# A change to a kernel

A Trainium2 kernel in raw Bass. Each change is traced through the code before it is run; then its result is given, and at the end why.

## The inputs

From the reference program:

~~~python
D_MODEL = 1024
BATCH = 1
SEQ = 512
DEPTH = 1
A_HEADS = 8
A_HEAD_DIM = 64
A_WIDTH = A_HEADS * A_HEAD_DIM
MOBA_BLOCK = 256
MOBA_TOPK = 3
MOBA_QCHUNK = 32
ROPE_THETA = 10000.0
B_HEADS = 4
B_HEAD_DIM = 128
B_WIDTH = B_HEADS * B_HEAD_DIM
MLSTM_CHUNK = 64
CONV_WIDTH = 4
D_FF = ((8 * D_MODEL + 3 * 256 - 1) // (3 * 256)) * 256
NORM_EPS = 1e-6
IN_SIZES = [A_WIDTH, A_WIDTH, A_WIDTH,
            2 * B_WIDTH,
            B_WIDTH, B_WIDTH,
            B_HEADS, B_HEADS,
            D_MODEL, D_MODEL]
IN_WIDTH = sum(IN_SIZES)
IN_SPLITS = [int(s) for s in np.cumsum(IN_SIZES)[:-1]]
CHUNK = 64
QBLK = 128
A_QBLK = CHUNK
HEAD_DIM = 64
A_DIM = A_HEADS * HEAD_DIM
IDX_HEADS = 8
IDX_DIM = 64
TOPK_MAX = 256
B_HEADS_2 = 8
B_DIM = B_HEADS_2 * HEAD_DIM
C_HEADS = 4
C_HEAD_DIM = 128
C_DIM = C_HEADS * C_HEAD_DIM
N_MEM = 256
N_BRANCH = 3
D_FF_2 = ((8 * D_MODEL // 3 + 255) // 256) * 256
REL_BUCKETS = 32
REL_MAX_DIST = 128
EPS = 1e-6
N_IN = sum(SPLIT_SIZES)
def setup_inputs(seed=0):
    out = dict(first_inputs(seed))
    for name, value in second_inputs(seed + 1).items():
        if name != "x":
            out[name + "_2"] = value
    return out
def setup_inputs(seed=0):
    import zlib
    import numpy as np
    out = dict(_drawn_inputs(seed))
    spreads = {}
    factors = {'b_igate': 64.0,
     'mlstm_norm_g': 3.429,
     'b_gate_2': 8.0,
     'g_mem_2': 8.0,
     'g_mix_post_2': 3.449,
     'g_ffn_pre_2': 3.342,
     'g_ffn_post_2': 16.196,
     'rel_bias_2': 4.226}
    for name, (base, spread) in spreads.items():
        noise = np.random.default_rng([zlib.crc32(name.encode()), seed]).standard_normal(out[name].shape)
        drawn = base * np.exp(spread * noise) if base else spread * noise
        out[name] = __import__('jax').numpy.asarray(drawn.astype(out[name].dtype))
    for name, factor in factors.items():
        out[name] = (out[name] * factor).astype(out[name].dtype)
    return out
~~~

## The kernel

This version passes the check below. Parts that the changes do not touch are left out, as marked.

~~~python
from contextlib import ExitStack, contextmanager
import numpy as np
import concourse.bass as bass
from concourse import mybir
from concourse.alu_op_type import AluOpType as ALU
F32 = mybir.dt.float32
F32R = mybir.dt.float32r
BF16 = mybir.dt.bfloat16
ACT = mybir.ActivationFunctionType
AX = mybir.AxisListType
P = 128
T = 512
QT = T // P
DM = 1024
KT = DM // P
# ... lines 16 to 18 left out
NHA, DA = 8, 64
# ... lines 20 to 27 left out
R = 3
AHEAD = R - 1
STAGES = [
    ("mk", 4), ("mv", 4), ("gif", 1), ("qkb", 8), ("vb", 4), ("ob", 4), ("va", 4), ("qa", 4), ("ka", 4),
    ("merge1", 24), ("out1", 8), ("ffn1", 44), ("down1a", 11), ("down1b", 11),
    ("iq", 4), ("ikw", 1), ("cq", 4), ("bv", 4), ("bq", 4), ("bk", 4), ("av", 4), ("aq", 4), ("ak", 4),
    ("merge2", 36), ("out2", 8), ("ffn2", 44), ("down2a", 11), ("down2b", 11),
]
FIRST = {}
# ... lines 37 to 40 left out
VEC = {}
_c = 0
for _name, _n in [("mem", KT), ("mix", KT), ("ffn", KT), ("fin", KT), ("mix2", KT), ("post2", KT), ("ffn2", KT),
                  ("fpost2", KT), ("bg", 3 * KT), ("conv", 4 * KT), ("mg", NHB), ("bi", 1), ("bf", 1)]:
    VEC[_name] = _c
    _c += _n
NVEC = _c
# ... lines 48 to 55 left out
class Tally:
    def __init__(self, eng, sem):
        self.eng, self.sem, self.base, self.local = eng, sem, 0, 0
    def value(self):
        return self.base + self.local
# ... lines 61 to 63 left out
    def step(self, ins):
        self.mark(ins)
        self.eng.wait_ge(self.sem, self.value())
# ... lines 67 to 69 left out
def repeat(eng, n, body):
    starts = [t.value() for t, _ in body]
    with eng.Fori(0, n) as i:
        for (t, per), s in zip(body, starts):
            t.base, t.local = i * per + s, 0
        yield i
    for (t, per), s in zip(body, starts):
        assert t.local == per, (t.sem, t.local, per)
        t.base, t.local = s + n * per, 0
def build(nc, stream, xT, memT, vecs, tabs, relb, outT):
    with ExitStack() as ctx, ExitStack() as work:
# ... lines 81 to 92 left out
        w_hi = fixed("w_hi", [P, R, DM], F32R)
        w_lo = fixed("w_lo", [P, R, DM], F32R)
# ... lines 95 to 104 left out
        vec = fixed("vec", [P, NVEC], F32)
# ... lines 106 to 114 left out
        before = kept[:, TAB["before"]:TAB["before"] + P]
# ... lines 116 to 118 left out
        tmp = [ar(f"tmp{i}", [P, T], F32, 98 + 2 * i) for i in range(6)]
# ... lines 120 to 131 left out
        sob = ar("sob", [P, 4, T], F32, 48)
        m1_hi = ar("m1_hi", [P, KT, T], F32R, 56)
        m1_lo = ar("m1_lo", [P, KT, T], F32R, 72)
# ... lines 135 to 164 left out
        bias = ar("bias", [P, NHA, T], F32, 82)
        st = [ar(f"st{i}", [P, T], F32, 64 + 2 * i) for i in range(4)]
        m2_hi = ar("m2_hi", [P, KT, T], F32R, 82)
        m2_lo = ar("m2_lo", [P, KT, T], F32R, 64)
# ... lines 169 to 175 left out
        ps = ctx.enter_context(nc.psum_tensor("ps", [P, 8, T], F32))
# ... lines 177 to 181 left out
        w_used = sem("w_used")
        bank_free = [sem(f"bank_free{b}") for b in range(8)]
        loads = {n: sem(f"ld_{n}") for n in ("x", "mem", "vec", "kept", "masks", "rope", "bias_in", "g1", "g2", "bias", "ikdup")}
        dve_step = sem("dve_step")
        act_step = sem("act_step")
# ... lines 187 to 189 left out
        def named(n):
            if n not in nsem:
                nsem[n] = sem(n)
            return nsem[n]
# ... lines 194 to 196 left out
        PER_NORM = {"sq": KT, "add": KT - 1, "acc": 1, "ms": 1, "rs": 1}
        def of_norm(name, kind, value):
            before_it = NORMS.index(name) * PER_NORM[kind] if kind in PER_NORM else SPLITS.index(name) * KT
            return named("norm_" + kind), before_it + value
# ... lines 201 to 207 left out
        def transposed_out(eng, own, name, steps, keys, s):
# ... lines 209 to 213 left out
            dst, src = tmp[2 + s % 2][:, 0:nk], ps[:, 4 + s % 2, 0:nk]
            if s % 2 == 0:
                own.step(eng.activation(dst, src, ACT.Copy))
            else:
                own.step(eng.tensor_copy(dst, src))
            eng.sem_inc(bank_free[4 + s % 2], 1)
            eng.sem_inc(named(f"{name}_pt{s % 2}"), 1)
        @block.sync
        def _(sp):
            sp.dma_start(mem_in[:], memT).then_inc(loads["mem"], 16)
            sp.dma_start(vec[:], vecs).then_inc(loads["vec"], 16)
# ... lines 225 to 235 left out
            with sp.Fori(1, UNITS // R) as i:
                for s in range(R):
                    sp.wait_ge(lo_ready, i * R + (s - R + 1))
                    sp.dma_start(w_raw[:, s], stream[bass.ds(i * R + s, 1)].rearrange("a p n -> (a p) n"))\
# ... lines 240 to 248 left out
        def _(pool):
            with pool.Fori(0, UNITS // R) as i:
                for s in range(R):
                    pool.wait_ge(hi_ready, i * R + (s + 1))
                    pool.tensor_tensor(w_lo[:, s], w_raw[:, s], w_hi[:, s].bitcast(F32), ALU.subtract)\
                        .then_inc(lo_ready, 1)
            for t in range(UNITS // R * R, UNITS):
                pool.wait_ge(hi_ready, t + 1)
                pool.tensor_tensor(w_lo[:, t % R], w_raw[:, t % R], w_hi[:, t % R].bitcast(F32), ALU.subtract)\
                    .then_inc(lo_ready, 1)
        @block.tensor
        def _(pe):
            uses = [Tally(pe, bank_free[b]) for b in range(8)]
            mine = Tally(pe, pe_step)
            def acquire(b):
                v = uses[b].value()
                if not (isinstance(v, int) and v == 0):
                    pe.wait_ge(bank_free[b], v)
                uses[b].use()
            def split_mm(out, wh, wl, xh, xl, start, stop):
                pe.matmul(out, wh, xh, start=start, stop=False)
                pe.matmul(out, wh, xl, start=False, stop=False)
                return pe.matmul(out, wl, xh, start=False, stop=stop)
            def tile_unit(t, slot, b, xh, xl, n=T, ready=None):
                pe.wait_ge(lo_ready, t + 1)
                acquire(b)
                for k in range(KT):
# ... lines 276 to 278 left out
                    m = split_mm(ps[:, b, 0:n], w_hi[:, slot, c], w_lo[:, slot, c], xh[:, k], xl[:, k],
                                 k == 0, k == KT - 1)
                m.then_inc(w_used, 1)
            def token_unit(t, j, banks, xh, xl, ready=None):
                pe.wait_ge(lo_ready, t + 1)
                for k2 in range(2):
                    for i, b in enumerate(banks):
                        if j == 0 and k2 == 0:
                            acquire(b)
                        k = 2 * j + k2
                        m = split_mm(ps[:, b, :], xh[:, k, i * P:i * P + P], xl[:, k, i * P:i * P + P],
                                     w_hi[:, t % R, k2 * T:k2 * T + T], w_lo[:, t % R, k2 * T:k2 * T + T],
                                     k == 0, k == KT - 1)
                m.then_inc(w_used, 1)
# ... lines 293 to 302 stand in the diff
                u = FIRST[name]
                for j in range(n):
                    tile_unit(u + j, (u + j) % R, j % 2, xh, xl, cols, ready if j == 0 else None)
            def tokens(name, banks, xh, xl):
                for j in range(4):
                    token_unit(FIRST[name] + j, j, banks, xh, xl)
            def tiles_loop(name, n, xh, xl, ready=None):
                u, turn = FIRST[name], 2 * R
                for j in range(turn):
                    tile_unit(u + j, (u + j) % R, j % 2, xh, xl, T, ready if j == 0 else None)
                turns = n // turn
                if turns > 1:
                    with repeat(pe, turns - 1, [(uses[0], turn // 2), (uses[1], turn // 2)]) as i:
                        for j in range(turn):
                            tile_unit(i * turn + (u + turn + j), (u + j) % R, j % 2, xh, xl)
                for j in range(turns * turn, n):
                    tile_unit(u + j, (u + j) % R, j % 2, xh, xl)
            def down(name, banks):
                u = FIRST[name]
                def unit(t, slot, xh, xl, first=False, last=False):
                    pe.wait_ge(lo_ready, t + 1)
                    for k2 in range(2):
                        for n, b in enumerate(banks):
                            if first and k2 == 0:
                                acquire(b)
                            c = slice(k2 * T + n * P, k2 * T + n * P + P)
                            m = split_mm(ps[:, b, :], w_hi[:, slot, c], w_lo[:, slot, c], xh(k2), xl(k2),
# ... lines 330 to 332 left out
                    m.then_inc(w_used, 1)
# ... lines 334 to 336 left out
                with pe.Fori(0, 3) as i:
                    for j in range(R):
                        def dyn(side, j=j):
                            return lambda k2: side[:, bass.ds(i * (2 * R) + (2 * (1 + j) + k2), 1)]\
# ... lines 341 to 343 left out
            def norm(name, n):
                acquire(2)
                pe.wait_ge(*of_norm(name, "acc", 1))
                pe.matmul(ps[:, 2, 0:n], ones, tmp_acc(name), start=True, stop=True).then_inc(named("norm_ms"), 1)
            def softmax_attention(name, steps, tile_of, head_q, head_k, keys, values, extra, out_of, opens, ready):
# ... lines 349 to 351 left out
                for i in range(n + 2):
                    if i < n:
                        h, t = steps[i]
                        b = 2 + i % 2
                        acquire(b)
# ... lines 357 to 359 left out
                        for j, (c0, c1, add) in enumerate(adds):
                            m = pe.matmul(ps[:, b, c0:c1], identb[:, :], add, start=False, stop=j == len(adds) - 1)
                        m.then_inc(named(name + "_s"), 1)
                    if 1 <= i <= n:
# ... lines 364 to 366 left out
                        acquire(b)
# ... lines 368 to 372 left out
                    if i >= 2:
                        s = i - 2
                        h, t = steps[s]
                        if opens(h, t):
                            acquire(out_of(h)[0])
# ... lines 378 to 397 left out
            acquire(4)
            acquire(5)
# ... lines 400 to 413 left out
            for j in range(9):
# ... lines 415 to 417 left out
                if j >= 1:
                    b = 6 + (j - 1) % 2
                    pe.wait_ge(named("rope_in"), j)
                    acquire(b)
# ... lines 422 to 424 left out
            acquire(2)
# ... lines 426 to 429 left out
            for h in range(NHB):
                acquire(7)
                pe.matmul(ps[:, 7, :], sel[:, h * P:h * P + P], rows[:, 5, :], start=True, stop=True)\
                  .then_inc(named("bc_negm"), 1)
                acquire(6)
                pe.matmul(ps[:, 6, :], sel[:, h * P:h * P + P], rows[:, 6, :], start=True, stop=True)\
                  .then_inc(named("bc_negmt"), 1)
                for i in range(QT + 1):
                    if i < QT:
                        b = 2 + i % 2
                        acquire(b)
                        if h == 0 and i == 0:
                            pe.wait_ge(named("qkb_done"), 8)
# ... lines 443 to 445 left out
                    if i >= 1:
                        j = i - 1
                        if j == 0:
                            acquire(4)
                            acquire(5)
# ... lines 451 to 453 left out
                        pe.matmul(ps[:, 5, j * P:T], ones, x, start=j == 0, stop=j == QT - 1)\
                          .then_inc(named("ml_nd"), 1)
                pe.wait_ge(named("ml_sq"), h + 1)
                acquire(6)
                pe.matmul(ps[:, 6, :], ones, tmp[1][:, :], start=True, stop=True).then_inc(named("ml_ms"), 1)
            softmax_attention(
                "moba", A_STEPS, None, hq(qa), hk(ka), KEYS, lambda h, kb: va[:, kb, h * DA:h * DA + DA],
                lambda t: [(t * P, t * P + P, maska[:, :])], pair_rows, lambda h, t: h % 2 == 0 and t == 0,
                [(consts, 3), (named("rope_done"), 8), (named("va_copied"), 4)])
# ... lines 463 to 469 stand in the diff
                        tile_unit(t, slot, (j % 3) % 2, u_hi, u_lo)
                    else:
                        up_unit(t, slot, *((ya_hi, ya_lo) if kind == "a" else (yb_hi, yb_lo)))
            tiles_loop("out1", 8, m1_hi, m1_lo, ready=named("m1_lo_done"))
            norm("n_ffn", T)
            tiles_loop("ffn1", 44, u_hi, u_lo, ready=("n_ffn", "lo"))
            pe.wait_ge(named("ffn1_a"), FT)
            down("down1a", [2, 3, 4, 5])
            down("down1b", [6, 7, 0, 1])
# ... lines 479 to 483 left out
            acquire(6)
# ... lines 485 to 490 left out
            for s, (t, h) in enumerate(I_STEPS):
                b = 2 + s % 4
                acquire(b)
# ... lines 494 to 513 left out
            for s in range(n + 2):
                if s < n:
                    h, i = B_STEPS[s]
                    b = 2 + s % 4
                    acquire(b)
# ... lines 519 to 535 left out
                if s >= 2:
# ... lines 537 to 539 left out
                    if h % 2 == 0 and i == QT - 1:
                        acquire(bo)
                        pe.matmul(ps[:, bo, :], zero_l[:, :], zero_r[:, :], start=True, stop=False,
                                  skip_group_check=True)
                    pe.wait_ge(named("sb_a"), j + 1)
                    pe.matmul(ps[p0:p1, bo, i * P:T], bv[:, i, h * DA:h * DA + DA], tmp[j % 2][:, 0:T - i * P],
                              start=False, stop=h % 2 == 1 and i == 0, skip_group_check=True)\
                      .then_inc(named("sb_av"), 1)
            softmax_attention(
                "dsa", A_STEPS, None, hq(aq), hk(ak), KEYS, lambda h, kb: av[:, kb, h * DA:h * DA + DA],
                lambda t: [(0, KEYS[t], pick[:, MOFF[t]:MOFF[t] + KEYS[t]])], pair_rows,
                lambda h, t: h % 2 == 0 and t == 0,
                [(named("aq_copied"), 4), (named("ak_copied"), 4), (named("av_copied"), 4), (named("picked"), 5)])
            pe.wait_ge(named("dsa_y"), 4)
# ... lines 554 to 560 stand in the diff
                        tile_unit(t, slot, (j % 3) % 2, u_hi, u_lo)
                    else:
                        up_unit(t, slot, *{"a": (y2a_hi, y2a_lo), "b": (y2b_hi, y2b_lo), "c": (y2c_hi, y2c_lo)}[kind])
            tiles_loop("out2", 8, m2_hi, m2_lo, ready=named("m2_lo_done"))
            norm("n_post2", T)
            norm("n_ffn2", T)
            tiles_loop("ffn2", 44, u_hi, u_lo, ready=("n_ffn2", "lo"))
            pe.wait_ge(named("ffn2_a"), FT)
            down("down2a", [2, 3, 4, 5])
            down("down2b", [6, 7, 0, 1])
            norm("n_fpost2", T)
        @block.scalar
        def _(act):
            own = Tally(act, act_step)
            def feed(t, slot, turn):
                act.wait_ge(landed[slot], 16 * turn + 16)
                if not (isinstance(t, int) and t < R):
                    act.wait_ge(w_used, t - (R - 1))
                act.activation(w_hi[:, slot], w_raw[:, slot], ACT.Copy).then_inc(hi_ready, 1)
# ... lines 580 to 589 left out
            def square(name, src, n, k):
                if k == 0:
                    own.step(act.activation(tmp[2][:, 0:n], src(k), ACT.Square))
                    act.sem_inc(named("norm_sq"), 1)
                else:
                    if k >= 3:
                        act.wait_ge(*of_norm(name, "add", k - 2))
                    act.activation(tmp[k % 2][:, 0:n], src(k), ACT.Square).then_inc(named("norm_sq"), 1)
            def root(name, n):
                act.wait_ge(*of_norm(name, "ms", 1))
                own.step(act.activation(tmp[3][:, 0:n], ps[:, 2, 0:n], ACT.Ln, scale=1.0 / DM, bias=small[:, 8:9]))
                act.sem_inc(bank_free[2], 1)
                act.activation(tmp[3][:, 0:n], tmp[3][:, 0:n], ACT.Exp, scale=-0.5).then_inc(named("norm_rs"), 1)
            def norm_hi(name, dst, n):
                for k in range(KT):
                    act.wait_ge(*of_norm(name, "u", k + 1))
                    act.activation(dst[:, k], tmp[4 + k % 2][:, 0:n], ACT.Copy).then_inc(named("norm_hi"), 1)
            def copies(name, n, dst, off=0, scale=1.0, cols=T, func=ACT.Copy):
                for j in range(n):
                    t = FIRST[name] + j
                    feed_after(t)
                    act.wait_ge(w_used, t + 1)
                    b = (j + off) % 2
                    own.step(act.activation(dst(j), ps[:, b, 0:cols], func, scale=scale))
                    act.sem_inc(bank_free[b], 1)
                    act.sem_inc(named(name + "_copied"), 1)
            def token_copies(name, banks, dst):
                for j in range(4):
                    feed_after(FIRST[name] + j)
                act.wait_ge(w_used, FIRST[name] + 4)
                for i, b in enumerate(banks):
                    own.step(act.activation(dst[:, i], ps[:, b, :], ACT.Copy))
                    act.sem_inc(bank_free[b], 1)
                    act.sem_inc(named(name + "_copied"), 1)
            def loop_turns(name, n, epilogue, per=2 * R):
                u, turns = FIRST[name], n // per
# ... lines 626 to 628 left out
                if turns > 1:
                    with repeat(act, turns - 1, body_of(per)) as i:
# ... lines 631 to 633 left out
                for j in range(turns * per, n):
# ... lines 635 to 639 left out
            def softmax_act(name, steps, keys, scale, src, opens_after, yhi):
                n = len(steps)
                for i in range(n + 3):
                    if i < n:
# ... lines 644 to 648 left out
                        own.step(act.activation(tmp[i % 2][:, 0:nk], src(i, nk), ACT.Exp, bias=small[:, i % 2:i % 2 + 1],
                                                scale=scale, accum_out=small[:, 2 + i % 2:3 + i % 2]))
                        if src is from_ps:
                            act.sem_inc(bank_free[2 + i % 2], 1)
                        act.sem_inc(named(name + "_p"), 1)
                    s = i - 1
                    if 0 <= s < n and s % 2 == 0:
                        transposed_out(act, own, name, steps, keys, s)
# ... lines 657 to 683 left out
            own.step(act.activation(gvals[:, 0:320], ps[0:NHA, 4, 0:320], ACT.Copy))
            act.sem_inc(bank_free[4], 1)
            own.step(act.activation(gvals[:, 320:640], ps[0:NHA, 5, 0:320], ACT.Copy))
            act.sem_inc(bank_free[5], 1)
# ... lines 688 to 692 left out
            act.wait_ge(loads["g1"], 16)
            act.dma_start(g_rep.rearrange("(p m) -> p m", p=P),
                          g_one.rearrange("(a m) -> a m", a=1).broadcast_to([P, NHA * 640])).then_inc(loads["g2"], 16)
            t = FIRST["gif"]
            feed_after(t)
            act.wait_ge(w_used, t + 1)
            own.step(act.activation(rows[:, 0, :], ps[0:4, 0, :], ACT.Copy))
            own.step(act.activation(rows[:, 1, :], ps[32:36, 0, :], ACT.Copy))
            act.sem_inc(bank_free[0], 1)
            act.sem_inc(named("rows_in"), 1)
# ... lines 703 to 728 stand in the diff
                feed_after(t)
                act.wait_ge(w_used, t + 1)
                if j >= 2:
                    act.wait_ge(named("rope_done"), j - 1)
                own.step(act.activation(tmp[j % 2][:, :], ps[:, j % 2, :], ACT.Copy,
                                        scale=DA ** -0.5 if j < 4 else 1.0))
                act.sem_inc(bank_free[j % 2], 1)
                act.sem_inc(named("rope_in"), 1)
            act.wait_ge(named("acol_ps"), 1)
            own.step(act.activation(acol[:, :], ps[:, 2, 0:QT * NHB], ACT.Copy))
            act.sem_inc(bank_free[2], 1)
            act.sem_inc(named("acol_done"), 1)
            act.wait_ge(named("rope_done"), 8)
            for h in range(NHB):
# ... lines 743 to 745 left out
                own.step(act.activation(tmp[0][:, :], ps[:, 6, :], ACT.Exp))
                act.sem_inc(bank_free[6], 1)
                for i in range(QT):
                    act.wait_ge(named("ml_arg"), QT * h + i + 1)
                    n = T - i * P
                    act.activation(em[i % 2][:, 0:n], em[i % 2][:, 0:n], ACT.Exp).then_inc(named("ml_w"), 1)
# ... lines 752 to 754 left out
                own.step(act.activation(tmp[3][:, :], ps[:, 6, :], ACT.Ln, scale=1.0 / DB, bias=small[:, 8:9]))
                act.sem_inc(bank_free[6], 1)
                act.activation(tmp[3][:, :], tmp[3][:, :], ACT.Exp, scale=-0.5).then_inc(named("ml_rs"), 1)
# ... lines 758 to 761 left out
            def merge_act(name, kinds, with_bias, turns):
                u = FIRST[name]
                n = len(kinds)
                gates = kinds.count("g")
                gate_used, gate_made = named(name + "_gused"), named(name + "_ge")
                used = Tally(act, gate_used)
                with repeat(act, turns, [(own, gates), (used, gates)]) as i:
                    for j, kind in enumerate(kinds):
                        feed_loop(u, j, i, n)
                        if kind != "g":
                            continue
                        g = j % 3
                        act.wait_ge(w_used, i * n + (u + j + 1))
# ... lines 775 to 785 stand in the diff
                u = FIRST[name]
                for j in range(8):
                    feed_after(u + j)
                    act.wait_ge(named(name + "_done"), j + 1)
                    square(norm_name, src, T, j)
            out_act("out1", "n_ffn", lambda k: hT[:, k])
            root("n_ffn", T)
            norm_hi("n_ffn", u_hi, T)
            def ffn_act(name):
                used = Tally(act, named(name + "_a"))
                made = named(name + "_e")
                def epilogue(t, j):
                    if j % 2 == 0:
# ... lines 799 to 806 stand in the diff
                u = FIRST[name]
                feed_after(u)
                if u + 10 + AHEAD < UNITS:
                    with act.Fori(0, 3) as i:
                        for j in range(R):
                            feed_loop(u + 1, j, i, R)
                    feed_after(u + 10)
                else:
                    for j in range(1, 11):
# ... lines 816 to 829 left out
            act.dma_start(bias[:, :, :], bass.AP(g_rep.tensor, 127, [[NHA * 640 - 1, P], [640, NHA], [1, T]]))\
               .then_inc(loads["bias"], 16)
# ... lines 832 to 834 left out
            act.wait_ge(w_used, t + 1)
            own.step(act.activation(ik[0:64, :], ps[0:64, 0, :], ACT.Copy))
            act.dma_start(ik[64:128, :], ik[0:64, :]).then_inc(loads["ikdup"], 16)
            own.step(act.activation(iwt[:, :], ps[64:64 + NHA, 0, :], ACT.Copy))
            act.sem_inc(bank_free[0], 1)
# ... lines 840 to 842 left out
            own.step(act.activation(iws[:, :], ps[:, 6, 0:QT * NHA], ACT.Copy, scale=IW_SCALE))
            act.sem_inc(bank_free[6], 1)
            act.sem_inc(named("iws_done"), 1)
            for s, (t, h) in enumerate(I_STEPS):
# ... lines 847 to 849 left out
                own.step(act.activation(tmp[2 + s % 2][:, 0:KEYS[t]], ps[:, 2 + s % 4, 0:KEYS[t]], ACT.Relu,
                                        scale=DA ** -0.5))
                act.sem_inc(bank_free[2 + s % 4], 1)
# ... lines 853 to 855 left out
            copies("bq", 4, lambda j: bq[:, j, :], 1, scale=DA ** -0.5)
            copies("bk", 4, lambda j: bk[:, j, :], 1)
            token_copies("av", [2, 3, 4, 5], av)
            copies("aq", 4, lambda j: aq[:, j, :], 1, scale=DA ** -0.5)
# ... lines 860 to 863 left out
            for s in range(n + 2):
                if s < n:
# ... lines 866 to 868 left out
                    own.step(act.activation(st[0][:, 0:w], st[0][:, 0:w], ACT.Exp))
                    if s >= 1:
                        act.wait_ge(named("sb_sp"), s)
                    act.activation(st[1][:, 0:w], st[0][:, 0:w], ACT.Ln, bias=1.0).then_inc(named("sb_ln"), 1)
                if 1 <= s <= n:
# ... lines 874 to 879 left out
                    own.step(act.activation(tmp[j % 2][:, 0:w], ps[:, 2 + j % 4, 0:w], ACT.Exp))
                    act.sem_inc(bank_free[2 + j % 4], 1)
# ... lines 882 to 890 left out
            merge_act("merge2", "ggaggbggc", True, 4)
# ... lines 892 to 903 left out
        def _(dve):
            own = Tally(dve, dve_step)
            step = own.step
            def v(name, k):
                return vec[:, VEC[name] + k:VEC[name] + k + 1]
            def add_square(name, n, k):
# ... lines 910 to 912 left out
                step(dve.tensor_tensor(tmp[2][:, 0:n], tmp[2][:, 0:n], tmp[k % 2][:, 0:n], ALU.add))
# ... lines 914 to 916 left out
            def norm_split(name, gain, src, n, hi, lo):
                dve.wait_ge(*of_norm(name, "rs", 1))
                def low(k):
                    dve.wait_ge(*of_norm(name, "hi", k + 1))
                    step(dve.tensor_tensor(lo[:, k], tmp[4 + k % 2][:, 0:n], hi[:, k].bitcast(F32), ALU.subtract))
                    dve.sem_inc(named("norm_lo"), 1)
                for k in range(KT):
                    step(dve.scalar_tensor_tensor(out=tmp[4 + k % 2][:, 0:n], in0=src(k), scalar=v(gain, k),
                                                  in1=tmp[3][:, 0:n], op0=ALU.mult, op1=ALU.mult))
                    dve.sem_inc(named("norm_u"), 1)
# ... lines 927 to 935 stand in the diff
                for i in range(n + 4):
                    s = i - 2
                    if 0 <= s < n and s % 2 == 1:
                        transposed_out(dve, own, name, steps, keys, s)
                    if i < n:
                        h, t = steps[i]
                        nk = keys[t]
                        src = ps[:, 2 + i % 2, 0:nk]
                        dve.wait_ge(named(name + "_s"), i + 1)
                        if i >= 2:
                            dve.wait_ge(named(name + "_p"), i - 1)
                        if biased:
                            c = T - nk
                            step(dve.tensor_tensor(tmp[4 + i % 2][:, 0:nk], src, bias[:, h, c:T], ALU.add))
                            dve.sem_inc(bank_free[2 + i % 2], 1)
                            src = tmp[4 + i % 2][:, 0:nk]
                        step(dve.tensor_reduce(small[:, 4:5], src, AX.X, ALU.max))
                        nb.step(dve.tensor_scalar(small[:, i % 2:i % 2 + 1], small[:, 4:5], -scale, None, ALU.mult))
                    s = i - 1
                    if 0 <= s < n:
                        dve.wait_ge(named(name + "_p"), s + 1)
                        step(dve.reciprocal(small[:, 5:6], small[:, 2 + s % 2:3 + s % 2]))
                        if s >= 2:
                            dve.wait_ge(named(name + "_t"), s - 1)
                        step(dve.tensor_scalar(diag[:, s % 2, :], ident, small[:, 5:6], None, ALU.mult))
                        dve.sem_inc(named(name + "_diag"), 1)
                    s = i - 4
                    if s >= 0 and opens_after(*steps[s]) is not None:
# ... lines 964 to 966 left out
                        dve.sem_inc(bank_free[b], 1)
# ... lines 968 to 974 left out
            dve.wait_ge(loads["vec"], 16)
# ... lines 976 to 983 left out
            step(dve.tensor_scalar(rows[:, 0, :], rows[:, 0, :], vec[0:4, VEC["bi"]:VEC["bi"] + 1], None, ALU.add))
            step(dve.tensor_scalar(rows[:, 1, :], rows[:, 1, :], vec[0:4, VEC["bf"]:VEC["bf"] + 1], None, ALU.add))
            step(dve.scalar_tensor_tensor(out=rows[:, 2, :], in0=rows[:, 1, :], scalar=-1.0, in1=rows[:, 1, :],
                                          op0=ALU.mult, op1=ALU.min))
            dve.sem_inc(named("rows_abs"), 1)
            step(dve.memset(rows[:, 7, :], 1.0))
            def conv(j):
# ... lines 991 to 993 left out
                dve.wait_ge(w_used, t + 1)
                c = VEC["conv"] + 4 * j
                step(dve.tensor_scalar(y[:, :], ps[:, b, :], vec[:, c + 3:c + 4], None, ALU.mult))
                for back in (1, 2, 3):
                    step(dve.scalar_tensor_tensor(out=y[:, back:T], in0=ps[:, b, 0:T - back],
                                                  scalar=vec[:, c + 3 - back:c + 4 - back], in1=y[:, back:T],
                                                  op0=ALU.mult, op1=ALU.add))
                dve.sem_inc(bank_free[b], 1)
                dve.sem_inc(named("conv_y"), 1)
# ... lines 1003 to 1009 stand in the diff
                dve.sem_inc(named("qkb_done"), 1)
            conv(0)
            dve.wait_ge(named("rows_ln"), 1)
            step(dve.tensor_scalar(rows[:, 1, :], rows[:, 1, :], 0.0, None, ALU.min))
            step(dve.tensor_tensor(rows[:, 1, :], rows[:, 1, :], rows[:, 2, :], ALU.subtract))
            step(dve.tensor_tensor_scan(rows[:, 2, :], rows[:, 7, :], rows[:, 1, :], 0.0, ALU.mult, ALU.add))
            step(dve.tensor_tensor(rows[:, 3, :], rows[:, 0, :], rows[:, 2, :], ALU.subtract))
            step(dve.tensor_tensor_scan(rows[:, 4, :], rows[:, 3, :], rows[:, 3, :], 0.0, ALU.max, ALU.max))
            step(dve.tensor_scalar(rows[:, 5, :], rows[:, 4, :], -1.0, None, ALU.mult))
            step(dve.tensor_tensor(rows[:, 6, :], rows[:, 5, :], rows[:, 2, :], ALU.subtract))
            dve.sem_inc(named("rows_done"), 1)
            for j in range(1, 8):
# ... lines 1022 to 1031 stand in the diff
                dve.wait_ge(named("rope_in"), j + 1)
                step(dve.tensor_tensor(dst, tmp[j % 2][:, :], cos[:, :], ALU.mult))
                dve.wait_ge(named("rope_perm"), j + 1)
                step(dve.tensor_tensor(tmp[2][:, :], ps[:, 6 + j % 2, :], sin[:, :], ALU.mult))
                dve.sem_inc(bank_free[6 + j % 2], 1)
# ... lines 1037 to 1042 stand in the diff
                    n = T - i * P
                    step(dve.tensor_scalar(em[i % 2][:, 0:n], ps[:, 7, i * P:T],
                                           acol[:, NHB * i + h:NHB * i + h + 1], 0.0, ALU.add, ALU.min))
                    dve.sem_inc(named("ml_arg"), 1)
                arg(0)
                for i in range(QT):
                    if i + 1 < QT:
                        arg(i + 1)
                    else:
                        dve.sem_inc(bank_free[7], 1)
# ... lines 1053 to 1055 left out
                    step(dve.tensor_tensor(w[:, 0:P], w[:, 0:P], upto, ALU.mult))
# ... lines 1057 to 1059 left out
                    step(dve.tensor_tensor(em[2 + i % 2][:, 0:n], ps[:, 2 + i % 2, 0:n], w[:, 0:n], ALU.mult))
                    dve.sem_inc(bank_free[2 + i % 2], 1)
# ... lines 1062 to 1064 left out
                step(dve.scalar_tensor_tensor(out=tmp[1][:, :], in0=ps[:, 5, :], scalar=-1.0, in1=tmp[1][:, :],
                                              op0=ALU.mult, op1=ALU.max))
                dve.sem_inc(bank_free[5], 1)
                step(dve.reciprocal(tmp[1][:, :], tmp[1][:, :]))
                step(dve.tensor_tensor(tmp[2][:, :], ps[:, 4, :], tmp[1][:, :], ALU.mult))
                dve.sem_inc(bank_free[4], 1)
                dve.sem_inc(named("ml_h"), 1)
                dve.wait_ge(named("ml_rs"), h + 1)
                step(dve.scalar_tensor_tensor(out=tmp[4][:, :], in0=tmp[2][:, :], scalar=v("mg", h), in1=tmp[3][:, :],
                                              op0=ALU.mult, op1=ALU.mult))
                step(dve.tensor_tensor(tmp[2][:, :], tmp[4][:, :], sob[:, h, :], ALU.mult))
                dve.sem_inc(named("ml_y"), 1)
                dve.wait_ge(named("yb_hi"), h + 1)
# ... lines 1078 to 1110 stand in the diff
                        k = i * 2 + g
                        acc = tmp[2 + g][:, :].unsqueeze(1)
                        hi = m_hi[:, bass.ds(k, 1)]
                        step(dve.tensor_scalar(hi, acc, 1.0, None, ALU.mult))
# ... lines 1115 to 1121 stand in the diff
                dve.sem_inc(bank_free[j % 2], 1)
                dve.sem_inc(named("out1_done"), 1)
                if j >= 1:
                    add_square("n_ffn", T, j - 1)
            add_square("n_ffn", T, KT - 1)
            norm_split("n_ffn", "ffn", lambda k: hT[:, k], T, u_hi, u_lo)
            def ffn_dve(name):
                u, per = FIRST[name], 2 * R
                made = Tally(dve, named(name + "_e"))
                dve.sem_inc(named(name + "_eused"), 1)
# ... lines 1132 to 1142 stand in the diff
                    a = tmp[3][:, :].unsqueeze(1)
                    step(dve.tensor_scalar(a_hi[:, bass.ds(k, 1)], a, 1.0, None, ALU.mult))
# ... lines 1145 to 1151 stand in the diff
                    pair(u + 2 * j, j)
            def down_ready(name, n):
                if n < 3:
                    dve.wait_ge(named(name), n + 1)
                else:
                    dve.wait_ge(w_used, FIRST[name] + 11)
            ffn_dve("ffn1")
            for half, (name, banks) in enumerate((("down1a", [2, 3, 4, 5]), ("down1b", [6, 7, 0, 1]))):
                for n, b in enumerate(banks):
                    k = 4 * half + n
                    down_ready(name, n)
                    step(dve.tensor_tensor(hT[:, k], ps[:, b, :], hT[:, k], ALU.add))
                    dve.sem_inc(bank_free[b], 1)
# ... lines 1165 to 1169 left out
            for k in range(KT):
                step(dve.scalar_tensor_tensor(out=hT[:, k], in0=hT[:, k], scalar=v("fin", k), in1=tmp[3][:, :],
                                              op0=ALU.mult, op1=ALU.mult))
# ... lines 1173 to 1178 left out
            for s, (t, h) in enumerate(I_STEPS):
# ... lines 1180 to 1183 left out
                if h == 0:
                    step(dve.tensor_scalar(w, x, c, None, ALU.mult))
                else:
                    step(dve.scalar_tensor_tensor(out=w, in0=x, scalar=c, in1=w, op0=ALU.mult, op1=ALU.add))
# ... lines 1188 to 1191 left out
            for t in range(1, QT):
# ... lines 1193 to 1197 left out
                step(dve.tensor_scalar(pick[:, MOFF[t]:MOFF[t] + KEYS[t]], w, TAKEN, MASKED,
                                       ALU.not_equal, ALU.mult))
# ... lines 1200 to 1206 left out
            for s in range(n + 2):
                if s < n:
# ... lines 1209 to 1218 left out
                    step(dve.scalar_tensor_tensor(out=st[0][:, 0:w], in0=sp[:, 0:w], scalar=-2.0, in1=z,
                                                  op0=ALU.mult, op1=ALU.add))
                    dve.sem_inc(named("sb_abs"), 1)
                    dve.wait_ge(named("sb_ln"), s + 1)
                    step(dve.tensor_tensor(sp[:, 0:w], sp[:, 0:w], st[1][:, 0:w], ALU.add))
                    step(dve.tensor_tensor(sp[:, 0:P], sp[:, 0:P], before, ALU.mult))
                    dve.sem_inc(named("sb_sp"), 1)
                    if i > 0:
# ... lines 1227 to 1229 left out
                        if i < QT - 1:
                            step(dve.tensor_tensor(new[:, (i + 1) * P:T], old[:, (i + 1) * P:T], sp[:, P:w], ALU.add))
                        step(dve.tensor_copy(new[:, i * P:(i + 1) * P], sp[:, 0:P]))
                        dve.sem_inc(named("sb_acc"), 1)
                if s >= 2:
                    j = s - 2
                    h, i = B_STEPS[j]
                    if h % 2 == 1 and i == 0:
                        y = h // 2
                        dve.wait_ge(named("sb_yhi"), y + 1)
                        step(dve.tensor_tensor(y2b_lo[:, y], ps[:, pair_bank(h), :], y2b_hi[:, y].bitcast(F32),
                                               ALU.subtract))
                        dve.sem_inc(bank_free[pair_bank(h)], 1)
# ... lines 1243 to 1249 stand in the diff
                dve.sem_inc(bank_free[j % 2], 1)
                dve.sem_inc(named("out2_done"), 1)
                if j >= 1:
                    add_square("n_post2", T, j - 1)
            add_square("n_post2", T, KT - 1)
            def post(name, gain, src, signal):
                dve.wait_ge(*of_norm(name, "rs", 1))
                for k in range(KT):
                    step(dve.scalar_tensor_tensor(out=tmp[4][:, :], in0=src[:, k], scalar=v(gain, k), in1=tmp[3][:, :],
                                                  op0=ALU.mult, op1=ALU.mult))
                    step(dve.tensor_tensor(hT[:, k], hT[:, k], tmp[4][:, :], ALU.add))
# ... lines 1261 to 1267 left out
            for half, (name, banks) in enumerate((("down2a", [2, 3, 4, 5]), ("down2b", [6, 7, 0, 1]))):
                for n, b in enumerate(banks):
# ... lines 1270 to 1272 left out
                    dve.sem_inc(bank_free[b], 1)
# ... lines 1274 to 1287 left out
def turns_of(kinds, gates, ups):
# ... lines 1289 to 1293 left out
def weight_stream(a):
# ... lines 1295 to 1307 left out
    s = {
# ... lines 1309 to 1313 left out
        "merge1": turns_of(None, [k_tiles(cols(w1, 3592 + DM * b, DM)) for b in range(2)],
# ... lines 1315 to 1322 left out
        "merge2": turns_of(None, [k_tiles(cols(w2, 4168 + DM * b, DM)) for b in range(3)],
# ... lines 1324 to 1332 left out
def packed_vectors(a):
    rows = np.zeros((P, NVEC), np.float32)
    def put(name, x):
        rows[:x.shape[0], VEC[name]:VEC[name] + x.shape[1]] = x
    for name, key in (("mem", "g_mem_2"), ("mix", "norm_mix_g"), ("ffn", "norm_ffn_g"), ("mix2", "g_mix_pre_2"),
                      ("post2", "g_mix_post_2"), ("ffn2", "g_ffn_pre_2"), ("fpost2", "g_ffn_post_2"),
                      ("bg", "b_gate_2"), ("mg", "mlstm_norm_g")):
# ... lines 1340 to 1345 left out
def tables():
# ... lines 1347 to 1370 left out
    put("sel", np.repeat(np.eye(NHB, dtype=np.float32), P, 1))
# ... lines 1372 to 1399 left out
~~~

## The check

Each version is built for the chip and then run in the instruction-level simulator with its race detector on. The run must end, and the outputs must be finite and agree with the reference within bounds. A version can fail by a data race, a semaphore race, a deadlock, NaN or inf, wrong values, a read of memory that it has not written, or a refusal by the build. The simulator fills memory that was never written with NaN and refuses most reads of bytes that still belong to an earlier tile.

## Change 1, to the kernel above

~~~diff
--- before.py
+++ after.py
@@ -293,10 +293,10 @@
             def up_unit(t, slot, yh, yl):
                 pe.wait_ge(lo_ready, t + 1)
                 for n2 in range(2):
-                    acquire(n2)
+                    acquire(2 + n2)
                     for k in range(4):
                         c = slice((4 * n2 + k) * P, (4 * n2 + k + 1) * P)
-                        m = split_mm(ps[:, n2, :], w_hi[:, slot, c], w_lo[:, slot, c], yh[:, k], yl[:, k],
+                        m = split_mm(ps[:, 2 + n2, :], w_hi[:, slot, c], w_lo[:, slot, c], yh[:, k], yl[:, k],
                                      k == 0, k == 3)
                 m.then_inc(w_used, 1)
             def tiles(name, n, xh, xl, cols=T, ready=None):
@@ -463,7 +463,7 @@
             pe.wait_ge(named("moba_y"), 4)
             pe.wait_ge(named("yb_done"), 4)
             u = FIRST["merge1"]
-            with repeat(pe, 4, [(uses[0], 4), (uses[1], 4)]) as i:
+            with repeat(pe, 4, [(uses[b], 2) for b in range(4)]) as i:
                 for j, kind in enumerate("ggaggb"):
                     t, slot = i * 6 + (u + j), (u + j) % R
                     if kind == "g":
@@ -554,7 +554,7 @@
             pe.wait_ge(named("mem_y"), 4)
             pe.wait_ge(named("sb_y"), 4)
             u = FIRST["merge2"]
-            with repeat(pe, 4, [(uses[0], 6), (uses[1], 6)]) as i:
+            with repeat(pe, 4, [(uses[b], 3) for b in range(4)]) as i:
                 for j, kind in enumerate("ggaggbggc"):
                     t, slot = i * 9 + (u + j), (u + j) % R
                     if kind == "g":
@@ -703,26 +703,21 @@
             for j in range(8):
                 t = FIRST["qkb"] + j
                 feed_after(t)
-                if j == 1:
+                if j == 0:
                     act.wait_ge(named("rows_abs"), 1)
                     own.step(act.activation(rows[:, 2, :], rows[:, 2, :], ACT.Exp))
                     act.activation(rows[:, 2, :], rows[:, 2, :], ACT.Ln, bias=1.0).then_inc(named("rows_ln"), 1)
                 act.wait_ge(named("conv_y"), j + 1)
-                act.activation(tmp[2 + j % 2][:, :], tmp[j % 2][:, :], ACT.Exp, scale=-1.0)\
-                   .then_inc(named("conv_e"), 1)
+                act.activation(tmp[2 + j % 2][:, :], tmp[j % 2][:, :], ACT.Sigmoid).then_inc(named("conv_e"), 1)
             token_copies("vb", [2, 3, 4, 5], vb)
             for j in range(4):
                 t = FIRST["ob"] + j
                 feed_after(t)
                 act.wait_ge(w_used, t + 1)
-                if j == 0:
-                    act.wait_ge(named("qkb_done"), 8)
-                if j >= 2:
-                    act.wait_ge(named("sob_done"), j - 1)
                 b = (j + 1) % 2
-                own.step(act.activation(tmp[2 + j % 2][:, :], ps[:, b, :], ACT.Exp, scale=-1.0))
+                own.step(act.activation(sob[:, j], ps[:, b, :], ACT.Sigmoid))
                 act.sem_inc(bank_free[b], 1)
-                act.sem_inc(named("sob_e"), 1)
+                act.sem_inc(named("sob_done"), 1)
             token_copies("va", [2, 3, 4, 5], va)
             for j in range(8):
                 t = FIRST["qa"] + j
@@ -775,11 +770,12 @@
                         act.wait_ge(gate_used, used.value() + 1)
                         used.use()
                         if with_bias:
-                            act.wait_ge(named(name + "_gx"), used.value())
-                            own.step(act.activation(tmp[g][:, :], tmp[g][:, :], ACT.Exp, scale=-1.0))
+                            act.sem_inc(named("gate_waited"), 1)
+                            b = vec[:, bass.ds(i * 2 + (VEC["bg"] + KT * (j // 3) + g), 1)]
+                            own.step(act.activation(tmp[g][:, :], ps[:, g, :], ACT.Sigmoid, bias=b))
                         else:
-                            own.step(act.activation(tmp[g][:, :], ps[:, g, :], ACT.Exp, scale=-1.0))
-                            act.sem_inc(bank_free[g], 1)
+                            own.step(act.activation(tmp[g][:, :], ps[:, g, :], ACT.Sigmoid))
+                        act.sem_inc(bank_free[g], 1)
                         act.sem_inc(gate_made, 1)
             merge_act("merge1", "ggaggb", False, 4)
             def out_act(name, norm_name, src):
@@ -799,8 +795,7 @@
                         act.wait_ge(w_used, t + 1)
                         act.wait_ge(named(name + "_eused"), used.value() + 1)
                         used.use()
-                        act.activation(tmp[0][:, :], ps[:, 0, :], ACT.Exp, scale=-1.0)\
-                           .then_inc(made, 1)
+                        act.activation(tmp[0][:, :], ps[:, 0, :], ACT.Sigmoid).then_inc(made, 1)
                 ffn_e["more"] = [(used, R)]
                 loop_turns(name, 44, epilogue)
             def down_act(name, norm_name, src, half):
@@ -927,9 +922,6 @@
                     if k >= 1:
                         low(k - 1)
                 low(KT - 1)
-            def sigmoid(dst, e):
-                step(dve.tensor_scalar(e, e, 1.0, None, ALU.add))
-                step(dve.reciprocal(dst, e))
             def softmax_dve(name, steps, keys, scale, biased, opens_after, yhi, ylo):
                 n = len(steps)
                 nb = Tally(dve, named(name + "_nb"))
@@ -1003,7 +995,6 @@
             def silu(j):
                 dve.wait_ge(named("conv_e"), j + 1)
                 e = tmp[2 + j % 2][:, :]
-                sigmoid(e, e)
                 step(dve.scalar_tensor_tensor(out=qkb[:, j, :], in0=tmp[j % 2][:, :],
                                               scalar=1.0 if j < 4 else DENSE_SCALE, in1=e,
                                               op0=ALU.mult, op1=ALU.mult))
@@ -1022,10 +1013,6 @@
                 conv(j)
                 silu(j - 1)
             silu(7)
-            for j in range(4):
-                dve.wait_ge(named("sob_e"), j + 1)
-                sigmoid(sob[:, j, :], tmp[2 + j % 2][:, :])
-                dve.sem_inc(named("sob_done"), 1)
             dve.wait_ge(loads["rope"], 64)
             for j in range(8):
                 dst = (qa if j < 4 else ka)[:, j % 4, :]
@@ -1037,6 +1024,7 @@
                 step(dve.tensor_tensor(dst, dst, tmp[2][:, :], ALU.add))
                 dve.sem_inc(named("rope_done"), 1)
             dve.wait_ge(named("acol_done"), 1)
+            dve.wait_ge(named("sob_done"), 4)
             for h in range(NHB):
                 dve.wait_ge(named("bc_negm"), h + 1)
                 def arg(i):
@@ -1078,33 +1066,26 @@
                 step(dve.tensor_tensor(yb_lo[:, h], tmp[2][:, :], yb_hi[:, h].bitcast(F32), ALU.subtract))
                 dve.sem_inc(named("yb_done"), 1)
             softmax_dve("moba", A_STEPS, KEYS, 1.0, False, pair_end, ya_hi, ya_lo)
-            def merge_dve(name, kinds, m_hi, m_lo, gate_bias):
+            def merge_dve(name, kinds, m_hi, m_lo):
                 u, n = FIRST[name], len(kinds)
                 branches = n // 3
                 made = Tally(dve, named(name + "_ge"))
-                count = 4 * branches + 2 + 4 * (branches - 1) + 4 + (2 * branches if gate_bias else 0)
+                count = 2 + 4 * (branches - 1) + 4
                 dve.sem_inc(named(name + "_gused"), 2)
                 with repeat(dve, 4, [(own, count), (made, 2 * branches)]) as i:
                     for br in range(branches):
-                        for g in range(2 if gate_bias else 0):
-                            dve.wait_ge(w_used, i * n + (u + 3 * br + g + 1))
-                            b = vec[:, bass.ds(i * 2 + (VEC["bg"] + KT * br + g), 1)]
-                            step(dve.tensor_scalar(tmp[g][:, :], ps[:, g, :], b, None, ALU.add))
-                            dve.sem_inc(bank_free[g], 1)
-                            dve.sem_inc(named(name + "_gx"), 1)
                         for g in range(2):
                             made.use()
                             dve.wait_ge(named(name + "_ge"), made.value())
-                            sigmoid(tmp[g][:, :], tmp[g][:, :])
                         dve.wait_ge(w_used, i * n + (u + 3 * br + 3))
                         for g in range(2):
                             acc = tmp[2 + g][:, :]
                             if br == 0:
-                                step(dve.tensor_tensor(acc, ps[:, g, :], tmp[g][:, :], ALU.mult))
-                                dve.sem_inc(bank_free[g], 1)
+                                step(dve.tensor_tensor(acc, ps[:, 2 + g, :], tmp[g][:, :], ALU.mult))
+                                dve.sem_inc(bank_free[2 + g], 1)
                             else:
-                                step(dve.tensor_tensor(tmp[4][:, :], ps[:, g, :], tmp[g][:, :], ALU.mult))
-                                dve.sem_inc(bank_free[g], 1)
+                                step(dve.tensor_tensor(tmp[4][:, :], ps[:, 2 + g, :], tmp[g][:, :], ALU.mult))
+                                dve.sem_inc(bank_free[2 + g], 1)
                                 step(dve.tensor_tensor(acc, acc, tmp[4][:, :], ALU.add))
                             dve.sem_inc(named(name + "_gused"), 1)
                     for g in range(2):
@@ -1115,7 +1096,7 @@
                         step(dve.tensor_tensor(m_lo[:, bass.ds(k, 1)], acc, m_hi[:, bass.ds(k, 1)].bitcast(F32),
                                                ALU.subtract))
                 dve.sem_inc(named(name[:1] + name[-1] + "_lo_done"), KT)
-            merge_dve("merge1", "ggaggb", m1_hi, m1_lo, False)
+            merge_dve("merge1", "ggaggb", m1_hi, m1_lo)
             for j in range(KT):
                 dve.wait_ge(w_used, FIRST["out1"] + j + 1)
                 step(dve.tensor_tensor(hT[:, j], ps[:, j % 2, :], hT[:, j], ALU.add))
@@ -1132,11 +1113,9 @@
                 def pair(t, k):
                     made.use()
                     dve.wait_ge(named(name + "_e"), made.value())
-                    e = tmp[0][:, :]
-                    sigmoid(tmp[1][:, :], e)
+                    step(dve.tensor_tensor(tmp[2][:, :], ps[:, 0, :], tmp[0][:, :], ALU.mult))
+                    dve.sem_inc(bank_free[0], 1)
                     dve.sem_inc(named(name + "_eused"), 1)
-                    step(dve.tensor_tensor(tmp[2][:, :], ps[:, 0, :], tmp[1][:, :], ALU.mult))
-                    dve.sem_inc(bank_free[0], 1)
                     dve.wait_ge(w_used, t + 2)
                     step(dve.tensor_tensor(tmp[3][:, :], ps[:, 1, :], tmp[2][:, :], ALU.mult))
                     dve.sem_inc(bank_free[1], 1)
@@ -1145,7 +1124,7 @@
                     step(dve.tensor_tensor(a_lo[:, bass.ds(k, 1)], a, a_hi[:, bass.ds(k, 1)].bitcast(F32), ALU.subtract))
                     dve.sem_inc(named(name + "_a"), 1)
                 turns = 44 // per
-                with repeat(dve, turns, [(own, 6 * R), (made, R)]) as i:
+                with repeat(dve, turns, [(own, 4 * R), (made, R)]) as i:
                     for j in range(R):
                         pair(i * per + (u + 2 * j), i * R + j)
                 for j in range(turns * R, FT):
@@ -1243,7 +1222,7 @@
                         dve.sem_inc(named("sb_y"), 1)
             dve.wait_ge(loads["bias"], 16)
             softmax_dve("dsa", A_STEPS, KEYS, 1.0, True, pair_end, y2a_hi, y2a_lo)
-            merge_dve("merge2", "ggaggbggc", m2_hi, m2_lo, True)
+            merge_dve("merge2", "ggaggbggc", m2_hi, m2_lo)
             for j in range(KT):
                 dve.wait_ge(w_used, FIRST["out2"] + j + 1)
                 step(dve.tensor_copy(o2[:, j], ps[:, j % 2, :]))
~~~

### Trace

1. Hunks in order.
- `up_unit`: ups move from banks 0/1 to 2/3.
- PE merge1 and merge2: `repeat` bodies become banks 0 to 3, with 2 and 3 uses each.
- ACT qkb: the `rows[:, 2]` Exp/Ln pair moves from j == 1 to j == 0, and `conv_e` now carries a Sigmoid in `tmp[2 + j % 2]`.
- ACT ob: the waits on `qkb_done` 8 and `sob_done` go, Sigmoid writes `sob[:, j]`, and ACT increments `sob_done`.
- `merge_act`: Sigmoid, with a bias from `vec` in merge2, a new `gate_waited`, and ACT frees bank g.
- `ffn_act`: Sigmoid into `tmp[0]`.
- DVE: `sigmoid`, its calls and the sob loop go; a wait on `sob_done` 4 is added before mLSTM; merge and ffn counts, banks and `_eused` placement change.

2. Bank tallies. In "ggaggb", gates j = 0, 1, 3, 4 take banks 0, 1, 0, 1 through `(j % 3) % 2`. Ups j = 2, 5 take 2 and 3 once each. That is 2 per bank per trip; merge2 gives 3 per bank. Both agree with `repeat`, so its assertion holds.

3. Who frees them? ACT does `act.sem_inc(bank_free[g], 1)` per gate, and DVE does `dve.sem_inc(bank_free[2 + g], 1)` per up. Trip 0 of merge1 frees each bank twice, and four trips free each 8 times against 8 acquires. `norm("n_ffn")` then acquires bank 2 with a matching count. Each bank has one outstanding use, and its release follows `w_used` of that use, so a change of releasing engine leaves no count that two increments can reach first.

4. DVE `own` counts. Branch 0 has 2 steps, each later branch 4, and the tail 4. For merge1 that is 2+4+4 = 10, for merge2 2+8+4 = 14; `count` yields the same. The ffn pair has two multiplies, one hi and one lo, so 4, matching `4 * R`. ACT still takes one step per gate.

5. Can `tmp[g]` be overwritten early in a merge? `_gused` starts at 2. Gate 2 waits for 3, reached only after DVE has multiplied by `tmp[0]` of branch 0. Trip 1 of merge2 starts at gate 6, waiting for 7, which is 2 plus five consumed gates, the fifth being the previous `tmp[0]`. DVE reads after `_ge`, incremented behind ACT's `own.step`. The buffer is protected.

6. The merge2 bias. Index `i * 2 + (VEC["bg"] + KT * (j // 3) + g)`: trip 0, j = 0 gives bg+0; trip 3, j = 7 gives 6+bg+16+1 = bg+23, the last of 24 columns. The removed DVE indexing gave the same. The operand is `[P,1]` in SBUF, and the Trainium skill (ScalarE: Activation LUTs) allows a per-partition pointer bias added before the function. The bytes landed before DVE's `loads["vec"]` wait, and DVE's `_gused` increments carry that order to ACT. `gate_waited` rises 6 per trip, and no printed line waits on it.

7. ffn. DVE multiplies `ps[:, 0]` by `tmp[0]`, completes the step, then increments `_eused`. ACT's next Sigmoid into `tmp[0]` waits for that. The later increment is needed now that `tmp[0]` is the factor itself, and it is in place.

8. The moved `rows_ln` pair. DVE increments `rows_abs` before calling `conv(0)`, so ACT at j == 0 can finish Exp and Ln before waiting for `conv_y` 1. DVE waits for `rows_ln` after `conv(0)`. No cycle.

9. qkb buffers. DVE order is conv(0), conv(1), silu(0), conv(2), silu(1), ..., conv(7), silu(6), silu(7). Before writing `tmp[2]` for j = 2, ACT waits for `conv_y` 3, after silu(0). For j = 7 it waits for `conv_y` 8, after silu(5). The sigmoid buffers are ordered.
After that wait, DVE still owes silu(6), reading `tmp[0]` and `tmp[2]`, and silu(7), reading `tmp[1]` and `tmp[3]`. ACT knows nothing about either.

10. What did the removed `act.wait_ge(named("qkb_done"), 8)` cover? One use was the ob write to `tmp[2]` and `tmp[3]`. ob now writes `sob`, so that use is gone. sob sits at 48 and is live together with `qkb` in mLSTM; `tmp` starts at 98. Some arena lines are left out, but PE readers before ob are behind `w_used`, and only silu(6) and silu(7) remain on DVE.

11. Does a later ACT write also lean on that wait? The next `tmp` writer is the qa/ka loop: `own.step(act.activation(tmp[j % 2][:, :], ps[:, j % 2, :], ...))`. Its waits are `w_used` t+1 and, only `if j >= 2`, `rope_done`.
- j = 0 writes `tmp[0]`, which silu(6) reads as `in0=tmp[j % 2]`.
- j = 1 writes `tmp[1]`, which silu(7) reads.
- j = 2 waits for `rope_done` 1, which follows both silus on DVE, so it is safe.
Before the change, `qkb_done` 8 in ob put j = 0 and j = 1 after all silus. Now neither has a direct wait on them.

12. Is there an indirect order? In ACT's queue between `conv_y` 8 and qa j = 0 stand the vb copies, the ob Sigmoids and the va copies. They wait on `w_used`, `landed` through `feed`, and their own steps. PE reaches qa through `lo_ready`, incremented by Pool after `hi_ready` from ACT, and through `acquire` of banks 0/1. The last qkb releases of those banks come from `conv`, before silu(6) and silu(7); the ob releases come from ACT. Banks 2 to 5 for va are freed by ACT. PE's printed wait on `qkb_done` is inside mLSTM, after the rope loop. PE lines 400 to 413 and 415 to 417 are left out, so a hidden DVE wait cannot be excluded, but no printed line supplies one.
The time that ob and va copies take makes an actual collision unlikely, yet elapsed time is not an order. The overview page of the Trainium skill says that engines run in parallel unless a semaphore stands between them.

13. Remaining places. DVE waits for `sob_done` 4 before mLSTM reads `sob`, and ACT supplies all four without needing mLSTM. Rope's DVE write of `tmp[2]` follows silu(6) on DVE and ACT's `conv_e`. Sigmoid replaces 1/(1+exp(-x)) with the same value, and the bias form adds b before the function. No numeric fault appears.

14. Weighing. Banks, counts, gate buffers and the bias column hold. The remaining fault is the write-after-read on `tmp[0]` and `tmp[1]`: silu(6) and silu(7) against qa copies 0 and 1, left unordered once the `qkb_done` wait went. A detector that follows semaphore order would be expected to report it first; values would probably be right on the usual timing. The forecast is a data race, with doubt kept for the omitted PE lines.

Verdict before the run: it fails with a data race (chance of passing: 23 in 100).

### Result

The version failed with a data race.

~~~text
RaceCondition: Single-core race (core 0)
WRITE(tmp0_67) without proper synchronization with prior op READ(tmp0_67) which is DVE instruction #97, but this WRITE is only synchronized with DVE instructions through #96.
Prior Instruction I-9135 : DVE TensorScalarPtr wait:S[conv_e]>=7 out=[dt.float32@qkb_81_set+3072:[[4096, 128], [1, 512]]] in=[dt.float32@tmp0_67_set:[[512, 128], [1, 512]], 0.0883883461356163, dt.float32@tmp2_69_set:[[512, 128], [1, 512]]] op0=AluOpType.mult reverse0=False op1=AluOpType.mult reverse1=False apply_transpose=False is_tensor_scalar_addr=False is_scalar_tensor_tensor=True is_tensor_tensor_scan=False negate_second_output=False  update:S[dve_step]++1
Current Instruction I-6260 : ACT Activation wait:S[w_used]>=30 out=[dt.float32@tmp0_67_set:[[512, 128], [1, 512]]] in=[dt.float32@ps_set:[[4096, 128], [1, 512]], 0, 0.125, 0] func=ActivationFunctionType.Copy  update:S[act_step]++1
~~~

## Trying a fix

Step 11 found this: the prior read, DVE #97 (`conv_e` >= 7), is silu(6) on `tmp[0]`; the ACT write behind `w_used` >= 30 is qa copy 0. Copy 1 shares the slip with silu(7). `qkb_done` 8 before copy 0 orders both.

~~~diff
--- before.py
+++ after.py
@@ -724,4 +724,6 @@
                 feed_after(t)
                 act.wait_ge(w_used, t + 1)
+                if j == 0:
+                    act.wait_ge(named("qkb_done"), 8)
                 if j >= 2:
                     act.wait_ge(named("rope_done"), j - 1)
~~~

`qkb_done` reaches 8 only behind the completed steps of silu(6) and silu(7), so qa copies 0 and 1 follow both reads. By then ACT has issued all eight `conv_e` increments, and no silu needs a qa copy, so no cycle arises. No count or space changes. What remains is a second fault hidden behind the first, in the merges or ffn; the printed counts and buffer orders there hold. Chance of passing: 85 in 100.

The patched version passed the check.

The run confirms that the wait removes the reported race and that none shows behind it; the patched version was not run on a chip. It cures the fault and keeps every hunk of the change. `qkb_done` 7 would do for copy 0 and 8 for copy 1, so the patch gives up copy 0's overlap with silu(7). The old wait in ob would also serve, but would hold back the `sob` writes.

## Why change 1 failed

The deciding rule is in the overview of the Trainium skill: engines run in parallel unless a semaphore orders them. Before the change, ob's `qkb_done` wait protected the later qa copies, because they stand behind it in ACT's queue. Its waits on `sob_done` at j = 2 and 3 did so as well, since DVE then raised that semaphore only after both silus. The change drops both orders. A chip has the same missing order: a late silu(6) or silu(7) would read a q projection in place of its convolution result.

The trace in hindsight. The forecast was right. Step 11 decided it by asking which later `tmp` writer leaned on the removed wait, and step 9 had already set out the DVE order that it needed. Step 14 is incomplete where it lays the lost order to the `qkb_done` wait alone: the old `sob_done` waits would still have kept it. Step 13 says too much with "the same value": `Sigmoid` is the same function, but it and `Exp` are approximated from tables, so the results need not be equal to the bit; the pass shows only agreement within the bounds. Step 12 rested partly on left-out PE lines; the result settles that they hold no order that covers silu(6). The message does not name silu(7) against copy 1, and no run tested that pair alone. The patched version's pass supports, for the simulator, the bank tallies, gate buffers, `own` counts and bias columns of steps 2 to 8, and shows no conflict in the arena bytes that step 10 could not see.

To carry over. When a change drops a wait, look past the stage that held it: ob wrote `tmp[2]` and `tmp[3]`, while the race is on `tmp[0]`. Check every later access that leaned on the wait, on the same engine or on one that it signals, against the accesses that the awaited increments stood behind. Where two touch the same bytes and one of them writes, some remaining order must cover the pair.
